# A change to a kernel

A Trainium2 kernel in Tile. Each change is traced through the code before it is run; then its result is given, and at the end why.

## The inputs

From the reference program:

~~~python
D_MODEL = 1024
BATCH = 1
SEQ = 256
DEPTH = 2
PLE_DIM = 256
MIX_WIDTH = 256
N_BRANCH = 4
S5_WIDTH = MIX_WIDTH
S5_GROUP = 16
S5_GROUPS = S5_WIDTH // S5_GROUP
S5_STATE = 64
MLA_HEADS = 4
MLA_NOPE = 64
MLA_ROPE = 32
MLA_V = 64
MLA_Q_LORA = 192
MLA_KV_LORA = 128
Q_BLOCK = 128
HG_HEADS = 4
HG_K = 64
HG_V = 64
HG_CHUNK = 16
RET_HEADS = 4
RET_K = 64
RET_V = 64
RET_CHUNK = 64
D_FF = 3584
N_EXPERTS = 8
TOP_K = 2
D_FF_EXPERT = 3584
MOE_BLOCK = 128
N_DENSE = (DEPTH + 1) // 2
N_MOE = DEPTH // 2
ROPE_BASE = 10000.0
EPS = 1e-5
NEG_INF = -1e30
ALPHA = (2 * DEPTH) ** 0.25
BETA = (8 * DEPTH) ** -0.25
IN_SPLITS = (S5_WIDTH, MLA_Q_LORA, MLA_KV_LORA, MLA_ROPE,
             HG_HEADS * HG_K, HG_HEADS * HG_K, HG_HEADS * HG_V, HG_HEADS * HG_V,
             RET_HEADS * RET_K, RET_HEADS * RET_K, RET_HEADS * RET_V, RET_HEADS * RET_V,
             N_BRANCH * D_MODEL)
D_IN = sum(IN_SPLITS)
kernel_name = 'hybrid_gated_s5_mla_hgrn2_retnet_deepnorm'
~~~

The reference program's inputs, by name, type and shape:

~~~text
x: float32 [1, 256, 1024]
p: float32 [2, 1, 256, 256]
positions: int32 [1, 256]
w_in: float32 [2, 1024, 6752]
s5_a_re: float32 [2, 16, 64]
s5_a_im: float32 [2, 16, 64]
s5_log_dt: float32 [2, 16]
s5_b_re: float32 [2, 16, 64, 16]
s5_b_im: float32 [2, 16, 64, 16]
s5_c_re: float32 [2, 16, 16, 64]
s5_c_im: float32 [2, 16, 16, 64]
s5_d: float32 [2, 256]
s5_w_glu: float32 [2, 256, 256]
mla_q_norm: float32 [2, 192]
mla_kv_norm: float32 [2, 128]
mla_w_uq: float32 [2, 192, 384]
mla_w_ukv: float32 [2, 128, 512]
hg_lb_raw: float32 [2, 256]
hg_norm: float32 [2, 256]
ret_gn_g: float32 [2, 256]
ret_gn_b: float32 [2, 256]
w_branch: float32 [2, 4, 256, 1024]
w_o: float32 [2, 1024, 1024]
ln1_g: float32 [2, 1024]
ln1_b: float32 [2, 1024]
ff_w_gate: float32 [1, 1024, 3584]
ff_w_up: float32 [1, 1024, 3584]
ff_w_down: float32 [1, 3584, 1024]
moe_router: float32 [1, 1024, 8]
moe_w_gate: float32 [1, 8, 1024, 3584]
moe_w_up: float32 [1, 8, 1024, 3584]
moe_w_down: float32 [1, 8, 3584, 1024]
ple_w_gate: float32 [2, 1024, 1024]
ple_w_proj: float32 [2, 256, 1024]
ln2_g: float32 [2, 1024]
ln2_b: float32 [2, 1024]
~~~

## The kernel

This version passes the check below. Parts that the changes do not touch are left out, as marked.

~~~python
import math
from contextlib import ExitStack
import numpy as np
import concourse.bass as bass
import concourse.tile as tile
from concourse import mybir
from concourse._compat import with_exitstack
F32 = mybir.dt.float32
F32R = mybir.dt.float32r
I32 = mybir.dt.int32
U8 = mybir.dt.uint8
U32 = mybir.dt.uint32
AF = mybir.ActivationFunctionType
OP = mybir.AluOpType
PSUM = bass.MemoryType.PSUM
AX = mybir.AxisListType
P = 128
T = 256
NT = 2
D = 1024
KD = D // P
DEPTH = 2
DIN = 6752
FF = 3584
NE = 8
# ... lines 26 to 28 left out
C_E = 0
# ... lines 30 to 70 left out
def split_const(x, bits, n):
    out = []
    for _ in range(n - 1):
# ... lines 74 to 76 left out
        out.append(v)
# ... lines 78 to 81 left out
def tile_trunk(ctx, tc, x, p, positions, w_in, s5_a_re, s5_a_im, s5_log_dt, s5_b_re, s5_b_im, s5_c_re, s5_c_im,
               s5_d, s5_w_glu, mla_q_norm, mla_kv_norm, mla_w_uq, mla_w_ukv, hg_lb_raw, hg_norm,
               ret_gn_g, ret_gn_b, w_branch, w_o, ln1_g, ln1_b, ff_w_gate, ff_w_up, ff_w_down,
               moe_router, moe_w_gate, moe_w_up, moe_w_down, ple_w_gate, ple_w_proj, ln2_g, ln2_b,
               cst_d, msk_d, out, dbg=None, stop=None):
    nc = tc.nc
    V, G_, S, PE = nc.vector, nc.gpsimd, nc.scalar, nc.tensor
    def dr(t, off, ap):
        return bass.AP(tensor=t.tensor, offset=t.offset + off, ap=ap)
# ... lines 91 to 93 left out
    sm = ctx.enter_context(tc.tile_pool(name="sm", bufs=4))
    drp = ctx.enter_context(tc.tile_pool(name="drp", bufs=1, space=bass.MemoryType.DRAM))
    ph = {}
# ... lines 97 to 100 left out
    def mm_bank(name):
        return ps.tile([P, 512], F32, tag="mm", bufs=4, name=name)
    def ax_bank(name):
        return ps.tile([P, 512], F32, tag="ax", bufs=4, name=name)
    def tmp(name, shape=None):
        return ph["tmp"].tile(shape or [P, 512], F32, tag="t2", bufs=ph["t2"], name=name)
    class Stream:
        def __init__(self):
            self.blocks, self.loaded, self.raws = [], 0, {}
            self.pieces, self.split, self.used, self.parts = [], 0, 0, {}
            self.free = [(wp, "raw", RAW_BUFS)] * RAW_BUFS
            self.pair = [((wp, "pair", HL_BUFS), None)] * HL_BUFS
            self.eng = V
        def add(self, key, src, cuts):
            b = len(self.blocks)
            self.blocks.append(src)
            for n, c in enumerate(cuts):
                self.pieces.append((key + (n,), b, c, n == len(cuts) - 1))
# ... lines 119 to 129 left out
        def start(self, n=None, cuts=1):
            for _ in range(len(self.free) if n is None else n):
                self.load(cuts)
        def grow(self, slots):
            self.free += slots
            self.start()
# ... lines 136 to 142 stand in the diff
                src = self.raws[b][0][:, r, c]
                slot = self.pair.pop(0)
                self.pair.append(slot)
                shape = [P, src.shape[1], src.shape[2]]
                n = shape[1] * shape[2]
                if n <= 1024:
                    both = slot[0][0].tile([P, 2] + shape[1:], F32R, tag=slot[0][1], bufs=slot[0][2], name="wparts")
                    hi, lo = both[:, 0], both[:, 1]
                else:
                    hi, lo = (q[0].tile(shape, F32R, tag=q[1], bufs=q[2], name="w" + t) for q, t in zip(slot, ("hi", "lo")))
                S.activation(hi, src, AF.Copy)
                eng = self.eng
                eng.tensor_tensor(lo, src, hi.bitcast(F32), op=OP.subtract)
                self.parts[self.split] = (hi, lo)
                self.split += 1
                if last:
                    self.free.append(self.raws.pop(b)[1])
                    self.load()
        def take(self, *key, further=True):
            assert self.pieces[self.used][0][:-1] == key, (self.pieces[self.used], key)
            self.ahead(self.used + (len(self.pair) if further else 1))
            r = self.parts.pop(self.used)
            self.used += 1
            return r
        def next(self):
            self.ahead(self.used + len(self.pair))
    RAW_BUFS, HL_BUFS, MORE_BUFS = 3, 3, 11
    T2, Y_BUFS = 12, 2
    ws = Stream()
    ALL = slice(None)
    def halves(n, per):
        return [(slice(r, r + per), ALL) for r in range(0, n, per)]
    side = []
    def start_side(gen):
        side.append([gen, 0])
        return side[-1]
# ... lines 179 to 195 left out
    def mm3(o, ah, al, bh, bl, start, stop):
        PE.matmul(o, ah, bh, start=start, stop=False)
        PE.matmul(o, ah, bl, start=False, stop=False)
        PE.matmul(o, al, bh, start=False, stop=stop)
    def rows(t, r0, k, c0, n, ld):
        return dr(t, r0 * ld + c0, [[ld, P], [ld * P, k], [1, n]])
    x_mid = drp.tile([T, D], F32, name="x_mid")
    x_rows = drp.tile([T, D], F32, name="x_rows")
    y_rows = drp.tile([(NE - 1) * P + 1, D], F32, name="y_rows")
    NONE = (NE - 1) * P
    def load_x(i):
        t = act.tile([P, NT, D], F32, tag="x", bufs=1, name="xt")
        for tt in range(NT):
# ... lines 209 to 217 left out
    ident = cst[:, C_E:C_E + P]
# ... lines 219 to 266 left out
    def setup(ready, pad):
# ... lines 268 to 285 left out
        for tt in range(NT):
# ... lines 287 to 305 left out
        S.activation(rcos, angr, AF.Sin, scale=0.5)
        S.activation(stab, thr, AF.Sin)
        S.activation(hh, thr, AF.Sin, scale=0.5)
# ... lines 309 to 322 left out
        V.tensor_scalar(ctab, hh, 1.0, None, op0=OP.add)
# ... lines 324 to 334 left out
        V.tensor_tensor(near, zc, z, op=OP.is_equal)
        V.copy_predicated(em, near, ser)
        yield 1
        nre, nim, den, t1, t2 = (small(n) for n in ("nre", "nim", "den", "t1", "t2"))
        V.tensor_scalar(mag, em, 1.0, None, op0=OP.add)
# ... lines 340 to 388 left out
    def s5_setup(i, s5, pad, bank, turn):
# ... lines 390 to 416 left out
        s5v = [ph["tmp"].tile([P, 8, 4, 32], F32, tag="t4", bufs=ph["t4"], name=n) for n in ("s5vr", "s5vi")]
        w = ph["tmp"].tile([P, 8, 4, 32], F32, tag="t4", bufs=ph["t4"], name="s5w")
# ... lines 419 to 446 left out
        for r in range(2):
            yield from turn()
            for h in range(2):
                tp = bank("vtp")
# ... lines 451 to 482 left out
        s5.update(q=s5q, vt=vt, toep=toep, dec=dec, c=rtc[:, gs, :], s=rts[:, gs, :], d=d_col(i))
    def split_out(hi, lo, src, scale=None):
        if scale is None:
            S.activation(hi, src, AF.Copy)
            V.tensor_sub(lo, src, hi.bitcast(F32))
        else:
            S.activation(hi, src, AF.Copy, scale=scale)
            V.scalar_tensor_tensor(lo, src, scale, hi.bitcast(F32), op0=OP.mult, op1=OP.subtract)
    def new_parts():
        return [act.tile([P, KD, T], F32R, tag=t, bufs=1, name=t) for t in ("xh", "xl")]
    def channel_parts(src, tt, hi, lo):
        tsl = slice(tt * P, tt * P + P)
        for h in range(2):
            tp = ax_bank("xtp")
# ... lines 497 to 500 left out
        G_.tensor_scalar(ap, ap, scale, EPS, op0=OP.mult, op1=OP.add)
        G_.tensor_tensor(ap, ap, mhalf[:, 0:n], op=OP.pow)
    def row_stats(src, tt):
        st = sm.tile([P, 2, 6], F32, tag="st", name="st")
# ... lines 505 to 510 left out
    def normalize(src, tt, mv, gb, dst=None, halves=(0, 1)):
# ... lines 512 to 521 left out
            t = [ph["more"][0].tile([P, 2, 512], F32, tag="ye", bufs=2, name="gb") for _ in range(2)]
# ... lines 523 to 527 left out
    def proj_tok(hi, lo, key, n, name, pieces=4, by_tile=False):
        banks = [mm_bank(name) for _ in range(NT)]
        def products(q, tt, w):
            tsl = slice(tt * P, tt * P + P)
            for r in range(2):
                kk = 2 * q + r
# ... lines 534 to 549 left out
    def proj_feat(hi, lo, key, nf, name):
        banks = [mm_bank(name) for _ in range(nf // 2)]
        per = 8 // nf
        for q in range(KD // per):
            wh, wl = ws.take(*key, q // 2)
            for r in range(per):
                kk = per * q + r
# ... lines 557 to 574 left out
    def s5_mixer(i, up, s5, res):
# ... lines 576 to 594 left out
        V.tensor_tensor_scan(wr, dec, za, 0.0, op0=OP.mult, op1=OP.add)
        yield 1
        V.tensor_tensor_scan(wi, dec, zc_, 0.0, op0=OP.mult, op1=OP.add)
# ... lines 598 to 620 left out
        V.tensor_scalar(y2, y2, 0.044715, 1.0, op0=OP.mult, op1=OP.add)
        V.tensor_mul(y2, y2, ya)
        S.activation(y2, y2, AF.Tanh, scale=math.sqrt(2.0 / math.pi))
        yield 1
        V.scalar_tensor_tensor(ya, y2, 1.0, ya, op0=OP.add, op1=OP.mult)
# ... lines 626 to 643 left out
        S.activation(sg, zps, AF.Tanh, scale=0.5)
# ... lines 645 to 647 left out
        hi, lo = y_parts("ya")
# ... lines 649 to 661 left out
    def tok_to_y(src, name, scale=None):
        tp = ax_bank(name)
# ... lines 664 to 666 left out
        hi, lo = y_parts(name)
# ... lines 668 to 670 left out
        t = ph["tmp"].tile([P, 256], F32, tag="rowb", bufs=3, name=name)
# ... lines 672 to 674 left out
        t = ph["tmp"].tile([P, 256], F32, tag="silu", bufs=2, name=name)
        S.activation(t, ps_ap, AF.Tanh, scale=0.5)
        o = ph["tmp"].tile([P, 256], F32, tag="gate", bufs=4, name=name + "g")
        V.scalar_tensor_tensor(o, t, 1.0, ps_ap, op0=OP.add, op1=OP.mult)
        return o
    def hgrn_in(i, qps, fps):
        own = act.tile([P, 4, 512], F32, tag="pr", bufs=1, name="hg")
# ... lines 682 to 685 left out
        S.activation(th_, qps, AF.Tanh, scale=0.5)
        over = tmp("over")
        V.scalar_tensor_tensor(over, fps, -1.0, xm, op0=OP.mult, op1=OP.subtract)
        V.scalar_tensor_tensor(q, th_, 1.0, qps, op0=OP.add, op1=OP.mult)
        S.activation(e, xm, AF.Exp)
        l1, l2 = tmp("l1"), tmp("l2")
        S.activation(l1, e, AF.Ln, bias=1.0)
# ... lines 693 to 715 left out
    def hgrn_mixer(i, q, k, pm, sm_, late, res):
# ... lines 717 to 721 left out
        bk = heads_scores(f2(k), f2(q), (T0, T1), (T0, T1), "hgd")
        for h in range(2):
            V.tensor_tensor(A[h], bk[h].rearrange("p (l t) -> p l t", l=4), idb, op=OP.mult)
        for j in range(8):
            m = 1 << j
            vw = lambda t: t.rearrange("p (n h m) -> p n h m", h=2, m=m)
            E, X = tmp("hgE"), tmp("hgX")
# ... lines 729 to 742 left out
            if j < 7:
                bk = heads_scores(f2(X), f2(X), (T0, T1), (T0, T1), "hgl")
# ... lines 745 to 747 left out
            else:
                bk = heads_scores(f2(X), f2(X), (T0,), (T1,), "hgo")
                off = [ph["tmp"].tile([P, 2, P], F32, tag="O%d" % h, bufs=1, name="hgO%d" % h) for h in range(2)]
# ... lines 751 to 762 left out
        for tt in range(NT):
# ... lines 764 to 771 left out
        for tt in range(NT):
# ... lines 773 to 790 left out
        V.tensor_tensor(vw(a), src, cos, op=OP.mult)
        V.tensor_tensor(vw(b), src, sin, op=OP.mult)
# ... lines 793 to 796 left out
        for tt in range(NT):
# ... lines 798 to 803 left out
    def ret_mixer(i, rs, late, res):
        yield 2
        rT = ph["tmp"].tile([P, 4, T], F32, tag="t4", bufs=ph["t4"], name="rT")
        for tt in range(NT):
            tp = ax_bank("rtp")
# ... lines 809 to 814 left out
        off = [ph["tmp"].tile([P, 2, P], F32, tag="O%d" % h, bufs=1, name="rO%d" % h) for h in range(2)]
        bk = heads_scores(kT, qT, (T0, T1), (T0, T1), "rs")
# ... lines 817 to 821 left out
        bk = heads_scores(kT, qT, (T0,), (T1,), "ro")
# ... lines 823 to 832 left out
        V.tensor_reduce(mu, o8, axis=AX.X, op=OP.add)
# ... lines 834 to 838 left out
        gbs = [ph["tmp"].tile([P, 256], F32, tag="gateb", bufs=2, name="rgbt") for _ in range(NT)]
        for tt in range(NT):
# ... lines 841 to 848 left out
        for tt in range(NT):
# ... lines 850 to 855 left out
    def mla_mixer(i, cn, res):
        t3 = lambda name, shape: ph["tmp"].tile(shape, F32, tag="t3", bufs=3, name=name)
# ... lines 858 to 864 left out
        for tt in range(NT):
# ... lines 866 to 870 left out
        kpe = ph["tmp"].tile([P, NT, 32], F32, tag="kpe", bufs=1, name="kpe")
        for tt in range(NT):
# ... lines 873 to 876 left out
        for tt in range(NT):
# ... lines 878 to 881 left out
        for tt in range(NT):
# ... lines 883 to 892 left out
        for tt in range(NT):
# ... lines 894 to 904 left out
        for tt in range(NT):
# ... lines 906 to 912 left out
        qT = ph["tmp"].tile([P, 4, T], F32, tag="t4", bufs=ph["t4"], name="mqT")
        kT = ph["tmp"].tile([P, 4, T], F32, tag="t4", bufs=ph["t4"], name="mkT")
        for src, dst in ((qs, qT), (ks, kT)):
            for tt in range(NT):
                tp = ax_bank("mtp")
                for h in range(4):
                    PE.transpose(tp[0:96, h * P:(h + 1) * P], src[:, tt, h, :], ident)
                S.copy(dst[0:96, :, tt * P:tt * P + P], tp[0:96, :].rearrange("p (h t) -> p h t", h=4))
            yield 1
        scale = 96.0 ** -0.5
        rs = sm.tile([P, NT, 4], F32, tag="mrs", bufs=1, name="mrs")
        ob = tmp("mob")
        units = [(0, (0, 1, 2, 3)), (1, (0, 1)), (1, (2, 3))]
        scs = []
        for tt, hs in units:
            n = (tt + 1) * P
            sp = ax_bank("msc")
            for c, h in enumerate(hs):
# ... lines 931 to 934 left out
            V.scalar_tensor_tensor(scv, sp.rearrange("p (c n) -> p c n", n=n), scale,
# ... lines 936 to 938 left out
            for c, h in enumerate(hs):
                S.activation(scv[:, c, :], scv[:, c, :], AF.Exp, bias=mx[:, c:c + 1], accum_out=rs[:, tt, h:h + 1])
            scs.append(sc)
            yield 1
        for (tt, hs), sc in zip(units, scs):
            wt = tmp("mwt")
            tp = ax_bank("mwp")
            for c in range(4):
                PE.transpose(tp[:, c * P:(c + 1) * P], sc[:, c * P:(c + 1) * P], ident)
            S.copy(wt, tp)
            yield 1
            o = ax_bank("mo")
            for c, h in enumerate(hs):
# ... lines 952 to 966 left out
    def plan_ffn(add, units, wg, wu, wd, r_in, r_out):
        last = None
        for e in units:
            for j in range(7):
                for nm, w in (("fg", wg), ("fu", wu)):
                    for h in range(2):
                        add((nm, e, j, h), r_in(w, e, 4 * h, 4, 512 * j, 512), halves(4, 2))
                if last:
# ... lines 975 to 992 stand in the diff
        down()
# ... lines 994 to 999 stand in the diff
            for b in range(KD // a):
                ws.add((key, i, b), rows(w_in, i * D + a * b * P, a, c0, n, DIN), halves(a, per))
        def gate(n, h):
            win(("g", n, h), 2656 + n * D + 512 * h, 512, 2)
        def branch(n):
            ws.add(("br", n, i), rows(w_branch, (i * 4 + n) * 256, 2, 0, D, D), [(ALL, slice(0, 512)), (ALL, slice(512, D))])
        def ple(c):
            ws.add(("pg", i, c), rows(ple_w_gate, i * D, 8, 256 * c, 256, D), halves(8, 4))
        cols_ = {"ig": (1120, 512, 2), "qf": (608, 512, 2), "u": (0, 256, 4), "c": (256, 352, 2), "qk": (1632, 512, 2),
                 "vg": (2144, 512, 2)}
        for q in SEQ[i]:
            if q in cols_:
                win(q, *cols_[q])
# ... lines 1013 to 1016 left out
        for c in range(4):
            ws.add(("wo", i, c), rows(w_o, i * D + 2 * c * P, 2, 0, D, D), halves(2, 1))
        ws.add(("pp", i), rows(ple_w_proj, i * 256, 2, 0, D, D), [(ALL, slice(0, 512)), (ALL, slice(512, D))])
        l = i // 2
        for c in range(4):
            ple(c)
        if i % 2 == 0:
            plan_ffn(ws.add, [0], ff_w_gate, ff_w_up, ff_w_down,
                     lambda w, e, r, k, c, n: rows(w, l * D + r * P, k, c, n, FF),
                     lambda w, e, r, k, c, n: rows(w, l * FF + r * P, k, c, n, D))
# ... lines 1027 to 1033 stand in the diff
            pad = act.tile([P, 2048], F32, tag="x", bufs=1, name="pad")
            yield from setup(ready, pad)
            yield from s5_setup(0, s5, pad, ax_bank, lambda: ())
        def val_gate(key, late, by_tile=False):
            b = proj_tok(xh, xl, key, 512, "pvg", by_tile=by_tile)
            v = tmp("hv", [P, NT, 256])
            g = []
            for tt in range(NT):
                S.copy(v[:, tt, :], b[tt][:, 0:256])
                g.append(silu2(b[tt][:, 256:512], "sg%d" % tt))
            late.update(v=v, g=g)
# ... lines 1045 to 1047 left out
        def sec_ig():
            val_gate(("ig", i), hl, True)
        def sec_qf():
# ... lines 1051 to 1053 left out
            gens[2] = start_side(hgrn_mixer(i, *hgrn_in(i, qf[0], qf[1]), hl, res))
# ... lines 1055 to 1061 left out
            cs = ph["tmp"].tile([P, NT, 352], F32, tag="cs", bufs=1, name="cs")
# ... lines 1063 to 1074 left out
        def gates(n, h):
            pool, tag = ((ph["pool"], "thg"), (act, "pr"), (act, "x"), (act, "pr"))[ORDER.index(n)]
            if h == 0:
                thg[n] = pool.tile([P, KD, T], F32, tag=tag, bufs=1, name="thg")
# ... lines 1079 to 1081 left out
            for b in range(2):
                S.activation(flat(thg[n], 2 * h + b), g[b], AF.Tanh, scale=0.5)
            pump()
            finished()
        parts = []
# ... lines 1087 to 1089 left out
        def branch(n, first=False, last=False):
            drain_side(gens[n], "mixer %d of layer %d" % (n, i))
            y = res[n]
            dump("y%s%d" % ("abcd"[n], i), y[0].bitcast(F32))
            if last:
                parts.extend(new_parts())
            for h in range(2):
                wh, wl = ws.take("br", n, i)
# ... lines 1098 to 1121 left out
        drain_side(gens[ORDER[3]], "mixer %d of layer %d" % (ORDER[3], i))
# ... lines 1123 to 1127 left out
        for tt in range(NT):
# ... lines 1129 to 1134 left out
    def ln_parts(src, add, gb, todo, banks, fill):
        parts = new_parts()
        st = [sm.tile([P, 2, 6], F32, tag="st", name="st") for _ in range(NT)]
# ... lines 1138 to 1166 left out
        with tc.manual_schedule(engines={mybir.EngineType.PE, mybir.EngineType.DVE, mybir.EngineType.Pool}):
            last_products(todo, banks, finish)
        ws.eng = V
        return parts
    def out_proj(i, mh, ml, xt, pj):
# ... lines 1172 to 1177 left out
        for kk in range(KD):
# ... lines 1179 to 1190 left out
        def add(tt, h, b):
            hs = slice(512 * h, 512 * h + 512)
            V.scalar_tensor_tensor(xt[:, tt, hs], xt[:, tt, hs], ALPHA, b, op0=OP.mult, op1=OP.add)
# ... lines 1194 to 1204 left out
        pr = act.tile([P, NT, D], F32, tag="pr", bufs=1, name="pr")
        S.mul(pr, xt, ALPHA)
        return xt, xh, xl, pr
    def ple_quarter(i, c, xh, xl, pj, pr):
        b = mm_bank("ppg")
        w = [ws.take("pg", i, c, further=q == 0) for q in range(2)]
        for tt in range(NT):
            tsl = slice(tt * P, tt * P + P)
            for kk in range(KD):
                wh, wl = w[kk // 4]
                mm3(b[:, tt * T:tt * T + T], xh[:, kk, tsl], xl[:, kk, tsl], wh[:, kk % 4, :], wl[:, kk % 4, :],
                    kk == 0 and tt == 0, kk == KD - 1 and tt == 1)
            pump()
        t = tmp("plt", [P, NT, 256])
        cs = slice(256 * c, 256 * c + 256)
        S.activation(t, b.rearrange("p (a n) -> p a n", a=2), AF.Tanh, scale=0.5)
        V.scalar_tensor_tensor(t, t, 1.0, pj[c], op0=OP.add, op1=OP.mult)
        G_.tensor_tensor(pr[:, :, cs], pr[:, :, cs], t, op=OP.add)
    def ffn(units, nt, before, down_end):
        def up_feat(u, j):
            bk = {}
            hi, lo = u["x"]
            for w in ("fg", "fu"):
                bk[w] = [mm_bank("pff") for _ in range(2)]
                for q in range(4):
                    wh, wl = u["take"](w, j, q // 2)
                    for r in range(2):
                        kk = 2 * q + r
                        for f in range(4):
                            fs = slice(f * P, f * P + P)
                            mm3(bk[w][f // 2][:, (f % 2) * T:(f % 2 + 1) * T], wh[:, r, fs], wl[:, r, fs],
                                hi[:, kk, :], lo[:, kk, :], kk == 0 and f % 2 == 0, kk == KD - 1 and f % 2 == 1)
                    pump()
            h2 = hidden()
            for b in range(2):
                g = tmp("ffg")
                S.activation(g, bk["fg"][b], AF.Silu)
                V.tensor_mul(g, g, bk["fu"][b])
                split_out(*(t[:, 2 * b:2 * b + 2, :].rearrange("p f t -> p (f t)") for t in h2), g)
            return h2, None
        def hidden():
            return [ph["pool"].tile([P, 4, nt * P], F32R, tag="ht" + t, bufs=2, name="ht" + t) for t in "hl"]
        def down(u, j, h2, side_, last):
            if side_:
                drain_side(side_, "turn")
            if j == 0:
                u["acc"] = [[ax_bank("pdn") for _ in range(2)] for _ in range(nt)]
            todo, late = [], 4 if last and nt > 1 else 0
            for c in range(4):
                kk = 4 * j + c
                w = u["take"]("fd", j, c // 2, further=c <= 4 - late)
                if late and c == 0:
                    ws.widen([])
                lh, ll = (t[:, c, :] for t in h2)
                if c >= 4 - late:
                    todo.append(((lh, ll), w, kk == 0, kk == 27))
                    continue
                for tt in range(nt):
                    tsl = slice(tt * P, tt * P + P)
                    for h in range(2):
                        hs = slice(512 * h, 512 * h + 512)
                        mm3(u["acc"][tt][h], lh[:, tsl], ll[:, tsl], w[0][:, 0, hs], w[1][:, 0, hs], kk == 0, kk == 27)
                pump()
            if j == 6:
                down_end(u, todo)
        pending = None
        for n, u in enumerate(units):
            for j in range(7):
                before(n, j)
                now = (u, j) + up_feat(u, j)
                if pending:
                    down(*pending, False)
# ... lines 1277 to 1332 stand in the diff
                before(n, j)
                now = u, j, up(u, j)
                if pending:
                    down(*pending)
                pending = now
        down(*pending)
    def dense(i, xh, xl, pj, pr, gb, s5):
        for c in range(4):
            ple_quarter(i, c, xh, xl, pj, pr)
        res = []
        def add(tt, h, b):
            hs = slice(512 * h, 512 * h + 512)
            V.tensor_add(pr[:, tt, hs], pr[:, tt, hs], b)
        def end(u, todo):
            res.extend(ln_parts(pr, add, gb, todo, u["acc"], [fill0, lambda: drain_side(s5_)]))
        def turn():
            while not ph["spare"]:
                yield 1
        pad = ph["pool"].tile([P, 2, D], F32, tag="gain1", bufs=1, name="pad").rearrange("p a d -> p (a d)")
        s5_ = start_side(s5_setup(i + 1, s5, pad, mm_bank, turn))
        def fill0():
            ph["spare"] = True
            for _ in range(4):
                step_side(s5_)
        ffn([dict(x=(xh, xl), take=lambda w, *k, **kw: ws.take(w, 0, *k, **kw))], NT, lambda n, j: None, end)
        return res
    def router(i):
        l = i // 2
        wr = tmp("wr", [P, KD, NE])
        wrh, wrl = (ph["pool"].tile([P, KD, NE], F32R, tag="wr" + n, bufs=1, name="wr" + n) for n in "hl")
        nc.sync.dma_start(wr, dr(moe_router, l * D * NE, [[NE, P], [NE * P, KD], [1, NE]]))
        split_out(wrh, wrl, wr)
        return wrh, wrl
    def moe(i, xt, xh, xl, pj, pr, wr, more, gains, write):
        l = i // 2
        iota = cst[:, C_IOTA:C_IOTA + P]
        pos, rank, sel, gw = (sm.tile([P, NT, NE], F32, tag=t, bufs=1, name=t) for t in ("pos", "rank", "sel", "gw"))
        nums = sm.tile([P, 2, NT], U32, tag="nums", bufs=1, name="nums")
        cnt = sm.tile([P, 1], I32, tag="cnt", bufs=1, name="cnt")
        def route():
            lg = sm.tile([P, NT, NE], F32, tag="lg", bufs=1, name="lg")
            mx = sm.tile([P, NT], F32, tag="rmx", bufs=1, name="rmx")
            low = cst[:, C_LOW:C_LOW + 64].rearrange("p (e j) -> p e j", e=8)
            lp, lq = ax_bank("lp"), ax_bank("lq")
            for kk in range(KD):
# ... lines 1378 to 1383 stand in the diff
            lj = lg[:, :, None, :].to_broadcast([P, NT, 8, 8])
            le = lg[:, :, :, None].to_broadcast([P, NT, 8, 8])
            ones = tmp("ones")
            G_.memset(ones[:, 0:P], 1.0)
# ... lines 1388 to 1395 left out
            V.tensor_add(c1, c1, c2)
            V.tensor_reduce(rank, c1, axis=AX.X, op=OP.add)
            V.tensor_scalar(sel, rank, 1.5, None, op0=OP.is_lt)
            V.tensor_mul(gw, gw, sel)
# ... lines 1400 to 1406 stand in the diff
            PE.matmul(pp[:, 16:32], ones[:, 0:P], se, start=True, stop=True)
            V.tensor_copy(pos, pp[:, 0:16].rearrange("p (a e) -> p a e", a=2))
            V.tensor_add(pos[:, 1, :], pos[:, 1, :], pp[:, 16:24])
            all_ = sm.tile([P, NE], F32, tag="all", bufs=1, name="all")
# ... lines 1411 to 1415 left out
        def prepare(pcol, scol, wcol, e):
# ... lines 1417 to 1423 left out
            tp = ax_bank("ohp")
            for tt in range(NT):
                PE.matmul(tp[:, 256:258], oh[:, tt, :], wt[:, tt, :], start=tt == 0, stop=tt == 1)
            if e.get("turned"):
# ... lines 1428 to 1433 stand in the diff
            S.copy(e["ws"], tp[:, 256:257])
# ... lines 1435 to 1441 stand in the diff
                both = act.tile([P, 2, KD, P], F32R, tag="xl" if e.get("odd") else "xh", bufs=1, name="ghl")
                gh, gl = both[:, 0], both[:, 1]
            e["x"] = gh, gl
            for k4 in range(2):
                b = ax_bank("gat")
# ... lines 1447 to 1452 stand in the diff
            t = places[place]
            G_.indirect_dma_start(t, None, src[:, :], bass.IndirectOffsetOnAxis(ap=idx, axis=0))
            return t
        def combine(e, parts):
            yield 1
            for tt in range(NT):
                for h, (yh, yl) in enumerate(parts):
                    cb = ax_bank("cmb")
                    PE.matmul(cb, e["ohT"][:, tt * P:tt * P + P], yh, start=True, stop=False)
                    PE.matmul(cb, e["ohT"][:, tt * P:tt * P + P], yl, start=False, stop=True)
                    hs = slice(512 * h, 512 * h + 512)
                    V.tensor_add(pr[:, tt, hs], pr[:, tt, hs], cb)
                    yield 1
        def rest_end(e):
            parts = []
            for h in range(2):
                both = ph["more"][0].tile([P, 2, 512], F32R, tag="ye", bufs=2, name="ye")
                yh, yl = both[:, 0], both[:, 1]
                split_out(yh, yl, e["acc"][0][h], e["ws"])
# ... lines 1472 to 1481 stand in the diff
            for h in range(2):
                nc.gpsimd.dma_start(y_rows[NONE:NONE + 1, 512 * h:512 * h + 512], zero[0:1, :])
            va, vb = (sm.tile([P, NT, NE], F32, tag=t, bufs=1, name=t) for t in ("va", "vb"))
            for e in range(NE - 1):
                V.tensor_scalar(va[:, :, e], pos[:, :, e], float(e * P - NONE), None, op0=OP.add)
            V.memset(va[:, :, NE - 1], 0.0)
# ... lines 1488 to 1491 left out
            for k in range(2):
                V.tensor_scalar(vb, rank, float(k), None, op0=OP.is_equal)
                V.tensor_mul(vb, vb, va)
                f = sm.tile([P, NT], F32, tag="nf", bufs=2, name="nf")
                V.tensor_reduce(f, vb, axis=AX.X, op=OP.add)
                V.tensor_copy(nums[:, k, :], f)
                yield 1
# ... lines 1499 to 1505 stand in the diff
                        V.tensor_add(pr[:, tt, hs], pr[:, tt, hs], got[tt][:, hs])
# ... lines 1507 to 1525 stand in the diff
                                      lambda tt: gw[:, tt, e:e + 1], es[e])
        for tt in range(NT):
            nc.gpsimd.dma_start(x_rows[tt * P:(tt + 1) * P, :], xt[:, tt, :])
# ... lines 1529 to 1552 stand in the diff
        with tc.If(many > P):
            rest = sm.tile([P, 3, NT, NE], F32, tag="rest", bufs=1, name="rest")
            V.tensor_scalar(rest[:, 0], pos, -float(P), None, op0=OP.add)
            V.tensor_copy(rest[:, 1], sel)
            V.tensor_copy(rest[:, 2], gw)
            with tc.For_i(0, NE, 1) as ei:
                now = sm.tile([P, 3, NT], F32, tag="now", bufs=1, name="now")
                V.tensor_copy(now, rest[:, :, :, 0])
                nxt = sm.tile([P, 3, NT, NE - 1], F32, tag="nxt", bufs=1, name="nxt")
                V.tensor_copy(nxt, rest[:, :, :, 1:NE])
                V.tensor_copy(rest[:, :, :, 0:NE - 1], nxt)
                more = Stream()
# ... lines 1565 to 1573 stand in the diff
                drain_side(e_["side"])
            for tt in range(NT):
                for h in range(2):
                    V.bn_stats(st[tt][:, h, :], pr[:, tt, 512 * h:512 * h + 512])
            write(pr, st, gb)
    def write(src, st, gb):
        o = act.tile([P, NT, D], F32, tag="xh", bufs=1, name="o")
        mv = [sm.tile([P, 3], F32, tag="mv", name="mv") for _ in range(NT)]
        for tt in range(NT):
            V.bn_aggr(mv[tt][:, 0:2], st[tt])
            rsqrt_eps(mv[tt][:, 1:2], 1.0, 1)
        G_.tensor_scalar(mv[1][:, 2:3], mv[1][:, 0:1], mv[1][:, 1:2], -1.0, op0=OP.mult, op1=OP.mult)
        hs = slice(512, 1024)
        S.activation(o[:, 1, hs], src[:, 1, hs], AF.Identity, scale=mv[1][:, 1:2], bias=mv[1][:, 2:3])
        G_.tensor_tensor(o[:, 1, hs], o[:, 1, hs], gb[0][1], op=OP.mult)
        G_.tensor_tensor(o[:, 1, hs], o[:, 1, hs], gb[1][1], op=OP.add)
        for tt, h in ((0, 0), (0, 1), (1, 0), (1, 1)):
            if (tt, h) != (1, 1):
                normalize(src, tt, mv[tt], gb, o, (h,))
            hs = slice(512 * h, 512 * h + 512)
# ... lines 1594 to 1598 left out
    ws.start(1, 2)
    ws.start(1)
    small_loads(nc.sync)
    ws.start()
    ready, s5 = set(), {}
    xh, xl = new_parts()
    for tt in range(NT):
        channel_parts(x0, tt, xh, xl)
    for i in range(DEPTH):
        last = i == DEPTH - 1
        pool = tc.tile_pool(name="mix%d" % i, bufs=1, reuse_waits="tile")
        tpool = tc.tile_pool(name="tmp%d" % i, bufs=1, reuse_waits="tile", side="right")
        ph.update(pool=pool.__enter__(), tmp=tpool.__enter__(), t2=T2, t4=3, y=Y_BUFS, branches=0, turns=0)
        ph.pop("left", None)
        order = tc.manual_schedule(engines={mybir.EngineType.SP})
        def end():
            if "left" not in ph:
                ph["left"] = 0
                order.__enter__()
                tpool.__exit__(None, None, None)
                if last:
# ... lines 1620 to 1626 stand in the diff
            ph["left"] -= n
        (mh, ml), xt = mixers(i, xh, xl, s5, ready, end)
        assert not side
        order.__exit__(None, None, None)
        if ph["left"]:
# ... lines 1632 to 1638 stand in the diff
        pj = [ph["pool"].tile([P, NT, 256], F32, tag="ht" + "hl"[c % 2], bufs=2, name="pj") for c in range(4)]
        wr = router(i) if i % 2 else None
        xt, xh, xl, pr = out_proj(i, mh, ml, xt, pj)
        dump("x1_%d" % i, xt)
        if i % 2 == 0:
            gb = gain_rows(ln2_g, ln2_b, i, (ph["pool"], "gain2", 1))
            xh, xl = dense(i, xh, xl, pj, pr, gb, s5)
            for tt in range(NT):
                nc.sync.dma_start(x_mid[tt * P:(tt + 1) * P, :], pr[:, tt, :])
        else:
            moe(i, xt, xh, xl, pj, pr, wr, more, lambda: gain_rows(ln2_g, ln2_b, i, ws.free.pop(0)), write)
        dump("x2_%d" % i, pr)
        pool.__exit__(None, None, None)
_INS = ['x', 'p', 'positions', 'w_in', 's5_a_re', 's5_a_im', 's5_log_dt', 's5_b_re', 's5_b_im', 's5_c_re', 's5_c_im',
        's5_d', 's5_w_glu', 'mla_q_norm', 'mla_kv_norm', 'mla_w_uq', 'mla_w_ukv', 'hg_lb_raw', 'hg_norm',
        'ret_gn_g', 'ret_gn_b', 'w_branch', 'w_o', 'ln1_g', 'ln1_b', 'ff_w_gate', 'ff_w_up', 'ff_w_down',
        'moe_router', 'moe_w_gate', 'moe_w_up', 'moe_w_down', 'ple_w_gate', 'ple_w_proj', 'ln2_g', 'ln2_b']
_OUTS = [((1, 256, 1024), 'float32')]
def kernel(**inputs):
# ... lines 1658 to 1664 left out
    consts = dict(zip(("cst", "msk"), const_blocks()))
    for name in _INS + ["cst", "msk"]:
        a = _np.ascontiguousarray(inputs[name] if name in inputs else consts[name])
        arrays[f"in_{name}_dram"] = a
        args.append(nc.dram_tensor(f"in_{name}_dram", a.shape, _mybir.dt.from_np(a.dtype), kind="ExternalInput").ap())
    for i, (shape, dtype) in enumerate(_OUTS):
        dt = _mybir.dt.from_np(_np.dtype(dtype))
        args.append(nc.dram_tensor(f"out_{i}_dram", shape, dt, kind="ExternalOutput").ap())
# ... lines 1673 to 1677 left out
~~~

## The check

Each version is built for the chip and then run in the instruction-level simulator with its race detector on. The run must end, and the outputs must be finite and agree with the reference within bounds. A version can fail by a data race, a semaphore race, a deadlock, NaN or inf, wrong values, a read of memory that it has not written, or a refusal by the build. The simulator fills memory that was never written with NaN and refuses most reads of bytes that still belong to an earlier tile. Tile gives a tile its slot at its first write; tiles of one tag take their slots in the order in which the code first writes them, while other ready work may be reordered; a deadlock over slots is found when the kernel is built. The race detector takes semaphore waits and drains, with what follows from them, as order. Queue order serves between TensorE's matmuls and transposes, except in the row-tile case below; on another engine it does not order a compute instruction's write after an earlier compute instruction's read, whatever the distance. It also counts as data races, when nothing orders them, two engines on one PSUM bank and 32-partition quadrant, reads included; two matmuls from different row tiles of one tiling mode into one bank and quadrant; and two Pool instructions in which different Q7 cores both read or both write the same 16 partitions, the cores being counted from each operand's start partition. A wait on an engine's compute instruction covers its earlier compute instructions. Most reads of SBUF or PSUM bytes last written under another tensor's name are refused, padding included.

## Change 1, to the kernel above

~~~diff
--- before.py
+++ after.py
@@ -136,7 +136,7 @@
         def widen(self, slots):
             self.pair = [q for q in self.pair if q[0][0] is wp] + [(q, None) for q in slots]
         def double(self, slots):
-            self.pair = [(q[0], m) for q, m in zip(self.pair, slots)]
+            self.pair = [(q[0], m) for q, m in zip(self.pair + [(slots[0], None)], slots)]
         def ahead(self, upto):
             while self.split < min(upto, len(self.pieces)):
                 key, b, (r, c), last = self.pieces[self.split]
@@ -975,18 +975,23 @@
                     plan_down(add, wd, r_out, *last)
                 last = e, j
         plan_down(add, wd, r_out, *last)
-    FE, PAIRS = 896, ((0, 3), (3, 7), (7, 10), (10, 14))
-    def plan_experts(add, units, wg, wu, wd, r_in, r_out, per=2):
+    STEPS = (2, 2, 2, 1)
+    def plan_experts(add, units, wg, wu, wd, r_in, r_out, per=1):
         last = None
+        of = lambda r: (r,) if per > 1 else ()
         def down():
             e, j = last
-            for c in range(*PAIRS[j]):
-                add(("fd", e, c), r_out(wd, e, 2 * c, 2, 0, D), halves(2, per))
+            for c in range(4 * j, 4 * j + 2 * STEPS[j]):
+                for r in range(per):
+                    add(("fd", e, c) + of(r), r_out(wd, e, 2 * c + r, 2 // per), [(ALL, ALL)])
         for e in units:
-            for j in range(4):
+            for j, n in enumerate(STEPS):
+                k = 4 // n
                 for nm, w in (("fg", wg), ("fu", wu)):
-                    for q in range(4):
-                        add((nm, e, j, q), r_in(w, e, 2 * q, 2, FE * j, FE), halves(2, per))
+                    for q in range(KD // k):
+                        for r in range(per):
+                            add((nm, e, j, q) + of(r), r_in(w, e, k * q + k // per * r, k // per, D * j, 512 * n),
+                                [(ALL, ALL)])
                 if last:
                     down()
                 last = e, j
@@ -994,6 +999,8 @@
     def plan_down(add, wd, r_out, e, j):
         for c in range(2):
             add(("fd", e, j, c), r_out(wd, e, 4 * j + 2 * c, 2, 0, D), halves(2, 1))
+    def down_rows(t, r0, c, n):
+        return dr(t, (r0 + 512 * (c // 4) + c % 4) * D, [[4 * D, P], [D, n], [1, D]])
     def plan(i):
         def win(key, c0, n, per):
             a = 4 if n > 256 else 8
@@ -1027,7 +1034,7 @@
         else:
             plan_experts(ws.add, range(NE), moe_w_gate, moe_w_up, moe_w_down,
                      lambda w, e, r, k, c, n: rows(w, (l * NE + e) * D + r * P, k, c, n, FF),
-                     lambda w, e, r, k, c, n: rows(w, (l * NE + e) * FF + r * P, k, c, n, D))
+                     lambda w, e, c, n: down_rows(w, (l * NE + e) * FF, c, n))
     def mixers(i, xh, xl, s5, ready, end):
         res, hl, rl = {}, {}, {}
         def prepare_s5():
@@ -1277,56 +1284,60 @@
                 pending = now
         down(*pending, True)
     def experts(units, before, down_end):
-        def pair(u, *key):
-            if u.get("per") == 1:
-                return [[t[:, 0] for t in u["take"](*key)] for _ in range(2)]
-            w = u["take"](*key)
-            return [[t[:, r] for t in w] for r in range(2)]
+        def block(u, n, *key):
+            per = u.get("per", 1)
+            parts = [u["take"](*key, *((r,) if per > 1 else ())) for r in range(per)]
+            return [[t[:, r] for t in w] for w in parts for r in range(n // per)]
         def up(u, j):
             bk = {}
             hi, lo = u["x"]
-            cols_ = [slice(FE // 2 * h, FE // 2 * (h + 1)) for h in range(2)]
+            n = STEPS[j]
+            k = 4 // n
+            g = [ph["pool"].tile([P, 4, P], F32, tag="ffg", bufs=3, name="ffg") for _ in range(n)]
+            turned = lambda b: b.rearrange("t (p c) -> t c p", c=4)
             for w in ("fg", "fu"):
-                bk[w] = [mm_bank("pff")[:, 0:FE // 2] for _ in range(2)]
-                for q in range(4):
-                    ab = pair(u, w, j, q)
-                    for h in range(2):
-                        for r in range(2):
-                            kk = 2 * q + r
-                            mm3(bk[w][h], hi[:, kk, :], lo[:, kk, :], *(t[:, cols_[h]] for t in ab[r]),
+                bk[w] = [mm_bank("pff") for _ in range(n)]
+                for q in range(KD // k):
+                    ab = block(u, k, w, j, q)
+                    for h in range(n):
+                        for r in range(k):
+                            kk = k * q + r
+                            mm3(bk[w][h], hi[:, kk, :], lo[:, kk, :], *(t[:, 512 * h:512 * h + 512] for t in ab[r]),
                                 kk == 0, kk == KD - 1)
+                    if (w, q) == ("fu", 0):
+                        for h in range(n):
+                            S.activation(g[h], turned(bk["fg"][h]), AF.Silu)
                     pump()
-            g = tmp("ffg", [P, FE])
-            for h in range(2):
-                S.activation(g[:, cols_[h]], bk["fg"][h], AF.Silu)
-                V.tensor_mul(g[:, cols_[h]], g[:, cols_[h]], bk["fu"][h])
             def turn():
-                yield 1
-                h2 = [ph["pool"].tile([P, 7, P], F32R, tag="ht" + t, bufs=2, name="ht" + t) for t in "hl"]
-                u.setdefault("h", {})[j] = h2
-                for a, n in ((0, 4), (4, 3)):
+                for h in range(n):
+                    V.tensor_tensor(g[h], g[h], turned(bk["fu"][h]), op=OP.mult)
+                    yield 1
+                for h in range(n):
                     tp = ax_bank("ftp")
-                    for c in range(n):
-                        PE.transpose(tp[:, c * P:(c + 1) * P], g[:, (a + c) * P:(a + c + 1) * P], ident)
-                    split_out(*(t[:, a:a + n, :].rearrange("p c t -> p (c t)") for t in h2), tp[:, 0:n * P])
+                    for c in range(4):
+                        PE.transpose(tp[:, c * P:(c + 1) * P], g[h][:, c, :], ident)
+                    yield 1
+                    h2 = [ph["pool"].tile([P, 4, P], F32R, tag="ht" + t, bufs=2, name="ht" + t) for t in "hl"]
+                    u.setdefault("h", {})[2 * j + h] = h2
+                    split_out(*(t.rearrange("p c t -> p (c t)") for t in h2), tp)
             return start_side(turn())
         def down(u, j, side_):
             drain_side(side_, "turn")
             if j == 0:
                 u["acc"] = [[ax_bank("pdn") for _ in range(2)]]
-            for c in range(*PAIRS[j]):
-                ab = pair(u, "fd", c)
+            for c in range(4 * j, 4 * j + 2 * STEPS[j]):
+                ab = block(u, 2, "fd", c)
                 for h in range(2):
                     hs = slice(512 * h, 512 * h + 512)
                     for r in range(2):
                         kk = 2 * c + r
-                        lh, ll = (t[:, kk % 7, :] for t in u["h"][kk // 7])
+                        lh, ll = (t[:, kk % 4, :] for t in u["h"][kk // 4])
                         mm3(u["acc"][0][h], lh, ll, *(t[:, hs] for t in ab[r]), kk == 0, kk == 27)
                     if c == 13 and u.get("final"):
-                        u["final"](h)
+                        u["scale"](h)
                 pump()
-            if j == 3 and not u.get("final"):
-                down_end(u)
+            if j == 3:
+                (u.get("final") or down_end)(u)
         pending = None
         for n, u in enumerate(units):
             for j in range(4):
@@ -1378,6 +1389,7 @@
                 mm3(lp[0:8, 0:T], wr[0][:, kk, :], wr[1][:, kk, :], xh[:, kk, :], xl[:, kk, :], kk == 0, kk == KD - 1)
             lgt = tmp("lgt")
             S.copy(lgt[0:8, 0:T], lp[0:8, 0:T])
+            yield 1
             for tt in range(NT):
                 PE.transpose(lq[:, 8 * tt:8 * tt + 8], lgt[0:8, tt * P:tt * P + P], ident[0:8, 0:8])
             V.tensor_copy(lg, lq[:, 0:16].rearrange("p (a e) -> p a e", a=2))
@@ -1400,7 +1412,7 @@
             V.tensor_reduce(mx, gw, axis=AX.X, op=OP.add)
             V.reciprocal(mx, mx)
             V.tensor_tensor(gw, gw, mx[:, :, None].to_broadcast([P, NT, NE]), op=OP.mult)
-            yield 2
+            yield 1
             pp = ax_bank("pp")
             se = sel.rearrange("p a e -> p (a e)")
             PE.matmul(pp[:, 0:16], cst[:, C_L:C_L + P], se, start=True, stop=True)
@@ -1428,6 +1440,7 @@
                 e["ohT"] = ohT = ph["pool"].tile([P, T], F32R, tag="ohT", bufs=1, name="ohT")
                 for tt in range(NT):
                     PE.transpose(tp[:, tt * P:tt * P + P], oh[:, tt, :], ident)
+            yield 1
             idx = sm.tile([P, 1], U32, tag="idx", bufs=2, name="idx")
             V.tensor_copy(idx, tp[:, 257:258])
             e["ws"] = sm.tile([P, 1], F32, tag="ws", bufs=2, name="ws")
@@ -1435,7 +1448,7 @@
             xg = rows_of(x_rows, idx, e.get("place", 0), "xg")
             if e.get("turned"):
                 S.copy(ohT, tp[:, 0:256])
-            yield 3 if e.get("first") else 5
+            yield 3 if e.get("first") else 6
             if e.get("first"):
                 gh, gl = (ph["more"][0].tile([P, KD, P], F32R, tag="ye", bufs=2, name="g" + t) for t in "hl")
             else:
@@ -1447,6 +1460,7 @@
                 for k in range(4):
                     ks = slice((4 * k4 + k) * P, (4 * k4 + k + 1) * P)
                     PE.transpose(b[:, k * P:(k + 1) * P], xg[:, ks], ident)
+                yield 1
                 split_out(*(t[:, 4 * k4:4 * k4 + 4, :].rearrange("p k t -> p (k t)") for t in (gh, gl)), b)
                 yield 1
         def rows_of(src, idx, place, name):
@@ -1472,10 +1486,13 @@
                 parts.append((yh, yl))
             e["side"] = start_side(combine(e, parts))
         def down_end(e):
-            y = ph["more"][0].tile([P, D], F32, tag="ye", bufs=2, name="ye")
-            for h in range(2):
-                S.activation(y[:, 512 * h:512 * h + 512], e["acc"][0][h], AF.Copy, scale=e["ws"])
-            nc.scalar.dma_start(y_rows[e["n"] * P:(e["n"] + 1) * P, :], y)
+            def store():
+                y = ph["more"][0].tile([P, D], F32, tag="ye", bufs=2, name="ye")
+                for h in range(2):
+                    S.activation(y[:, 512 * h:512 * h + 512], e["acc"][0][h], AF.Copy, scale=e["ws"])
+                    yield 1
+                nc.scalar.dma_start(y_rows[e["n"] * P:(e["n"] + 1) * P, :], y)
+            start_side(store())
         def numbers():
             zero = tmp("zero")
             G_.memset(zero[0:1, :], 0.0)
@@ -1499,7 +1516,7 @@
         def collect():
             for k in range(2):
                 got = [rows_of(y_rows, nums[:, k, tt:tt + 1], tt, "yg") for tt in range(NT)]
-                yield 6
+                yield 8
                 for tt in range(NT):
                     for h in range(2):
                         hs = slice(512 * h, 512 * h + 512)
@@ -1507,19 +1524,21 @@
                         yield 1
         def first_rows():
             yield from route()
-            yield 1
             yield from prep(0)
         st = [sm.tile([P, 2, 6], F32, tag="st", name="st") for _ in range(NT)]
-        def final(h):
-            e, hs = es[-1], slice(512 * h, 512 * h + 512)
+        ye = []
+        def scale(h):
+            ye.append(tmp("yef"))
+            S.activation(ye[h], es[-1]["acc"][0][h], AF.Copy, scale=es[-1]["ws"])
+        def final(e):
             drain_side(state["c"], "rows of the others")
-            y = tmp("yef")
-            S.activation(y, e["acc"][0][h], AF.Copy, scale=e["ws"])
-            for tt in range(NT):
-                cb = ax_bank("cmb")
-                PE.matmul(cb, e["ohT"][:, tt * P:tt * P + P].bitcast(F32), y, start=True, stop=True)
-                V.tensor_add(pr[:, tt, hs], pr[:, tt, hs], cb)
-                V.bn_stats(st[tt][:, h, :], pr[:, tt, hs])
+            for h in range(2):
+                hs = slice(512 * h, 512 * h + 512)
+                for tt in range(NT):
+                    cb = ax_bank("cmb")
+                    PE.matmul(cb, e["ohT"][:, tt * P:tt * P + P].bitcast(F32), ye[h], start=True, stop=True)
+                    V.tensor_add(pr[:, tt, hs], pr[:, tt, hs], cb)
+                    V.bn_stats(st[tt][:, h, :], pr[:, tt, hs])
         es = [dict(n=e, first=e == 0, odd=e % 2, turned=e == NE - 1, place=e % 2, take=lambda w, *k, e=e, **kw: ws.take(w, e, *k, **kw)) for e in range(NE)]
         def prep(e):
             return prepare(lambda tt: pos[:, tt, e:e + 1], lambda tt: sel[:, tt, e:e + 1],
@@ -1529,24 +1548,27 @@
         both_ = act.tile([P, NT, D], F32, tag="x", bufs=1, name="rows")
         places = [both_[:, n, :] for n in range(2)]
         state = {"p": start_side(first_rows())}
+        order = tc.manual_schedule(engines={mybir.EngineType.PE, mybir.EngineType.DVE, mybir.EngineType.Activation})
+        order.__enter__()
         step_side(state["p"])
         ple_quarter(i, 0, xh, xl, pj, pr)
         ple_quarter(i, 1, xh, xl, pj, pr)
         ws.widen([])
-        ws.double([more] * HL_BUFS)
+        ws.double([more] * (HL_BUFS + 1))
         ple_quarter(i, 2, xh, xl, pj, pr)
         ple_quarter(i, 3, xh, xl, pj, pr)
         def before(e, j):
             if j == 0:
                 drain_side(state["p"], "preparation of %d" % e)
-            if j == 2 and e + 1 < NE:
+            if j == 1 and e + 1 < NE:
                 state["p"] = start_side(prep(e + 1))
-            if (e, j) == (1, 1):
+            if (e, j) == (1, 0):
                 start_side(numbers())
             if (e, j) == (NE - 1, 1):
                 state["c"] = start_side(collect())
-        es[-1]["final"] = final
+        es[-1].update(scale=scale, final=final)
         experts(es, before, down_end)
+        order.__exit__(None, None, None)
         gb = gains()
         write(pr, st, gb)
         many = nc.values_load(cnt[0:1, 0:1], min_val=0, max_val=T)
@@ -1565,9 +1587,12 @@
                 def blk(w, e, r0, k, c0, n):
                     v = w[l, bass.ds(ei, 1)].rearrange("o (a p) n -> p (o a) n", p=P)
                     return v[:, r0:r0 + k, c0:c0 + n]
-                plan_experts(more.add, [0], moe_w_gate, moe_w_up, moe_w_down, blk, blk, 1)
+                def blk_down(w, e, c, n):
+                    v = w[l, bass.ds(ei, 1)].rearrange("o (a c) n -> a (o c) n", c=4)
+                    return v[P * (c // 4):P * (c // 4 + 1), c % 4:c % 4 + 1, :]
+                plan_experts(more.add, [0], moe_w_gate, moe_w_up, moe_w_down, blk, blk_down, 2)
                 more.start()
-                e_ = dict(turned=True, per=1, take=lambda w, *k, **kw: more.take(w, 0, *k, **kw))
+                e_ = dict(turned=True, per=2, take=lambda w, *k, **kw: more.take(w, 0, *k, **kw))
                 drain_side(start_side(prepare(lambda tt: now[:, 0, tt:tt + 1], lambda tt: now[:, 1, tt:tt + 1],
                                               lambda tt: now[:, 2, tt:tt + 1], e_)))
                 experts([e_], lambda n, j: None, rest_end)
@@ -1620,7 +1645,7 @@
                     mix_pool.__exit__(None, None, None)
                     more_pool = ctx.enter_context(tc.tile_pool(name="more", bufs=1, reuse_waits="tile", side="right"))
                     ph["more"] = more_pool, "more", MORE_BUFS
-                    ph["left"] = MORE_BUFS - 3
+                    ph["left"] = MORE_BUFS - 5
                     ph["gb1"] = gain_rows(ln1_g, ln1_b, i, None)
             n = min(ph["left"], 2)
             ws.grow([ph["more"]] * n if n else [])
@@ -1632,7 +1657,7 @@
             ws.grow([ph["more"]] * ph["left"])
         pool.__exit__(None, None, None)
         pool = tc.tile_pool(name="ffn%d" % i, bufs=1, reuse_waits="tile")
-        ph.update(pool=pool.__enter__(), t2=4 - last, t4=3, y=0, spare=False)
+        ph.update(pool=pool.__enter__(), t2=4, t4=3, y=0, spare=False)
         ph["tmp"] = ph["pool"]
         more = ph["more"] if last else (ph["pool"], "more", 2)
         ws.widen([more] * 2)
~~~

### Trace

1. The hunks, in order.
 - `double` adds a fourth pair, made wholly of `slots[0]`.
 - `plan_experts` uses STEPS (2,2,2,1) with columns in units of 512. `down_rows` gives strided down weights.
 - `experts` gets `block`, one PSUM bank per 512 columns, "ffg" tiles [P,4,P] with 3 bufs, "ht" tiles [P,4,P], and an early Silu.
 - `route` and `prepare` change their yields.
 - `down_end` becomes a side generator, `store`.
 - `collect` waits 8. `final` is split into `scale` and `final`. PE, DVE and Activation get a manual order.
 - `before` starts the preparation at j=1 and the numbers at (1,0).
 - The rare path uses per=2 and `blk_down`.
 - MORE_BUFS minus 5 raw slots; t2 is 4.

2. `double`: after `widen([])` the pair list holds three wp entries. Adding `(more, None)` makes four, and zip with four slots gives (wp,more) three times and (more,more) once. That is 3+2 = 5 "more" tiles for parts. Raw slots take `ph["left"] = MORE_BUFS - 5` = 6, and 6+5 = 11 = MORE_BUFS. Count agrees.

3. Piece sizes. With n=2, k=2 a piece is 2 x 1024 = 2048 elements; with n=1, k=4 it is 4 x 512 = 2048; a down piece is 2 x 1024. All exceed 1024, so `hi` and `lo` are separate 8 KiB tiles. `take` splits up to used+4, and the piece at used+3 takes the slot of used-1, whose products are already written in the code. No conflict among live pieces.

4. Rare path, per=2: pieces are 1 x 1024 or 2 x 512, so `both` is used. `block` takes two pieces before their products. The second take splits used+3 into the slot of the first piece. Does that cycle? The split waits for the first piece's matmuls, and those need only pieces already split. The removed `pair` with per 1 did two takes as well, and this part lies after `order.__exit__`. Keys are `(w, 0, j, q, r)` on both sides. No cycle.

5. Hidden ordering. `turned` views column 4p+c as [t,c,p], so `g[h][:, c, :]` transposed puts column 4p+c on partition p. `down_rows` steps 4*D per partition, from row 512*(c//4) + c%4. For kk=5: block 1, c=1, rows 512+1+4p; the left operand is `u["h"][1]`, index 1. For kk=27: block 6, c=3; `h[2*3+0]` is block 6. `blk_down` yields row 4a+c with a from P*(c//4), the same rows. Values agree.

6. PSUM and "ffg". up(0) uses 2+2 "mm" banks. up(1) first reuses the fg banks, read by the early Silu, then the fu banks, read by the turn's multiplies. Four "ffg" tiles are wanted across two steps with 3 bufs, so the second Silu of up(1) needs a tile of up(0) freed. Four pumps come before that Silu. If each pump advances the turn once, they run mult 0, mult 1, transposes 0, then split 0 with transposes 1. Both g tiles then have their last readers placed before the Silu in code order.
 If the turn were not advanced there, Activation in manual order would hold the Silu ahead of later weight splits, while the freeing transposes would sit behind the fu matmuls on PE, whose banks wait for the turn's multiplies. So the scheme relies on a turn advancing at every pump even while `prep`, `numbers` or `store` is also active. `pump` itself is in the omitted lines 179 to 195.

7. "ht": 2 bufs per tag. Step j makes n tiles in its turn, drained before down(j). In down(0), c=0..3 read h[0] and h[1]. The next tiles are written in turn(1), whose splits come after down(0)'s products if they come after up(2) begins. turn(1) starts at the end of up(1), before down(0), and down(0) pumps four times: mult, mult, transposes, split. The fourth pump follows c=3, so h[0] and h[1] are already read in code order. No cycle on PE.

8. `final`: `scale(h)` makes two "t2" tiles of 4 after the last product of each half. `final(u)` runs once after the loop and drains collect first. `e["ohT"]` is written by `S.copy` in prepare, drained at (7,0). `ye[h]` has its writer. These reads are covered.

9. `down_end` and its readers. Before the change both activations and the store to `y_rows` were emitted at once. Now `start_side(store())` only appends: `side.append([gen, 0])` runs nothing. The store needs three resumptions: activation h=0 with `yield 1`, activation h=1 with `yield 1`, then `nc.scalar.dma_start(y_rows[...], y)`.
 For e=0..5 many pumps pass before any reader. The last one is e=6. By the loop of `experts`, n=7, j=0 runs before(7,0), up(7,0), then down(6,3). There c=12 and c=13 each pump, and afterwards `(u.get("final") or down_end)(u)` appends store(6). No pump follows inside down.

10. Next trip, n=7, j=1: before(7,1) executes `state["c"] = start_side(collect())`. store(6) has had zero resumptions, and nothing drains it: no handle is kept. up(7,1) reaches its first pump after fg q=0.
 If all ready sides advance, store(6) does only activation h=0, and collect's first resumption emits `rows_of(y_rows, nums[:, k, tt:tt + 1], tt, "yg")` for both row halves with k=0. The DMA writing rows 768 to 895 of `y_rows` comes at the third pump.
 `yield 8` comes after the gathers, so it delays the adds, not the reads.

11. Does something still order the store before that gather? Tile derives dependencies from code order. A gather emitted first reads first, and the later store becomes a write after a read. So the semaphores enforce the wrong order rather than mending it, and this would not show as a race. The k=1 gathers come at least eight pumps later, after the store.

12. Effect: tokens whose best expert is 6 have `nums[:,0]` in 768..895. Those DRAM rows have never been written when gathered, and `y_rows` is a fresh tile. The simulator's NaN goes through `V.tensor_add(pr[:, tt, hs], pr[:, tt, hs], got[tt][:, hs])` into `bn_stats` and the output. With 256 tokens over 8 experts some such token is nearly certain. Only a pump that advances one side in list order, or some hidden drain, would place the store first. Step 6 points against the former.

13. Remaining places. numbers() starts at (1,0), and `nums` is written long before (7,1). "idx" and "ws" have 2 bufs: prep(e+1) at j=1 writes the second `ws` while the store of e-1 still reads the older one, early in j=1, ahead in the side list. `kx[...]` style PSUM operands of Pool do not occur; the new multiplies are on Vector with one PSUM input, which the Trainium skill's PSUM page allows.

14. Weighing: indices, slots and banks close. The deferred store of expert 6 against collect's immediate gather does not close on the printed lines; it hangs on the omitted `pump`, which step 6 suggests advances every side. The forecast is NaN in the output from unwritten rows of `y_rows`. A slot deadlock under the manual order is a lesser possibility.

Verdict before the run: it produces NaN or inf (chance of passing: 36 in 100).

### Result

The version produced NaN or inf.

~~~text
NonfiniteError: y_rows_74 has 14336 nan elements, 10.9375% of the runs that the gather moves
~~~

## Trying a fix

Steps 9 to 12 found it: 14336 elements are 14 rows of 1024, 10.9375% of the 128 rows one gather moves from `y_rows`. They fit expert 6, whose `store` is still pending. The repair must emit that store before the first gather of `collect`.

~~~diff
--- before.py
+++ after.py
@@ -1493,5 +1493,5 @@
                     yield 1
                 nc.scalar.dma_start(y_rows[e["n"] * P:(e["n"] + 1) * P, :], y)
-            start_side(store())
+            state["s"] = start_side(store())
         def numbers():
             zero = tmp("zero")
@@ -1566,4 +1566,5 @@
                 start_side(numbers())
             if (e, j) == (NE - 1, 1):
+                drain_side(state["s"], "rows of %d" % (e - 1))
                 state["c"] = start_side(collect())
         es[-1].update(scale=scale, final=final)
~~~

At (7, 1) the latest handle is that of expert 6, so both activations and the DMA precede every gather in code order, and Tile makes the gathers wait. The activations wait only for products of `down(6, 3)`, already placed, so the manual order gains no cycle. No tile is added. The remaining risk is a second fault behind the NaN, in `final` or in the rare path, since the run stopped at a gather. Chance of passing: 85 in 100.

The patched version passed the check.

The run confirms that draining the store of expert 6 before `collect` starts cures the fault; the patched version was not run on a chip. It gives up spreading that one store over later pumps. Starting `collect` at (7, 2) would likely do too, resting on the left-out `pump`. "wait only for products of `down(6, 3)`" is false: they also need `e["ws"]` and a "ye" slot that the store of expert 4 frees. "every gather" holds for those from `y_rows`; the eight experts' gathers from `x_rows` come earlier. That `drain_side` runs a generator to its end rests on left-out lines; the pass bears it out.

## Why change 1 failed

Dependencies follow the code order, so a store traced after a gather waits for it instead of feeding it. Before the change `down_end` traced both activations and the store at once, which put the store of expert 6 ahead of `collect`. On a chip the gather would fetch whatever the DRAM held, so it would be harmed too (not run). The deciding rule comes from the code order; the message reports its result.

The trace in hindsight. The forecast was right, by the real cause. Steps 9 to 11 decided it. Recounted, 6 * 128 = 768 and 7 * 128 - 1 = 895 hold, as do 6 + 5 = 11 tiles and the four pumps of step 6. Step 13's phrase "`kx[...]` style PSUM operands" uses a name that is not printed; its point stands on the printed lines, since the new multiply is `g[h]` with `bk["fu"][h]` on Vector. Its phrase "writes the second `ws`" is false: with 2 bufs, the `ws` of e-1 and of e hold both slots, so the one of e+1 takes the slot of e-1. In the code its write comes after the last read by the store of e-1 if every pump advances both sides, which also rests on the left-out `pump`: the read is in the store's second resumption, the write in the third of `prepare`. Step 12's path to the output was not run, since the error is raised on the gather's rows. Steps 6, 7, 10 and 12 rested on the left-out `pump`; the result settles that the store did not come first. The slot deadlock doubted in step 14 did not occur: the build finished, and the patched version passed.

To carry over. When a write moves from immediate code into a generator advanced by pumps, count its resumptions up to the write for the last unit, and compare them with the first read that any other code or generator can trace in the meantime; a yield after the read delays nothing.
